# A change to a kernel

A Trainium2 kernel in raw Bass. Each change is traced through the code before it is run; then its result is given, and at the end why.

## The inputs

From the reference program:

~~~python
D_MODEL = 2048
BATCH = 1
SEQ = 1024
DEPTH = 1
CHUNK = 64
EPS = 1e-6
S5_WIDTH = D_MODEL // 2
S5_GROUP = 16
S5_GROUPS = S5_WIDTH // S5_GROUP
S5_STATE = 64
S5_DT_MIN = 1e-3
S5_DT_MAX = 1e-1
RET_HEADS = 8
RET_WIDTH = D_MODEL // 2
RET_V_HEAD = RET_WIDTH // RET_HEADS
RET_QK_HEAD = RET_V_HEAD // 2
RET_QK = RET_HEADS * RET_QK_HEAD
ROPE_BASE = 10000.0
COL_SIZES = (S5_WIDTH, S5_WIDTH, RET_QK, RET_QK, RET_WIDTH, RET_WIDTH, D_MODEL, D_MODEL)
IN_COLS = 2 * S5_WIDTH + 2 * RET_QK + 2 * RET_WIDTH + 2 * D_MODEL
SPLIT_IDX = (S5_WIDTH,
             2 * S5_WIDTH,
             2 * S5_WIDTH + RET_QK,
             2 * S5_WIDTH + 2 * RET_QK,
             2 * S5_WIDTH + 2 * RET_QK + RET_WIDTH,
             2 * S5_WIDTH + 2 * RET_QK + 2 * RET_WIDTH,
             2 * S5_WIDTH + 2 * RET_QK + 2 * RET_WIDTH + D_MODEL)
kernel_name = "hybrid_s5_retention_gated_block"
_drawn_inputs = setup_inputs
def setup_inputs(seed: int = 0) -> dict:
    key = jax.random.key(seed)
    ks = jax.random.split(key, 20)
    f32 = jnp.float32
    nrm = lambda k, s: jax.random.normal(k, s, f32)
    x = nrm(ks[0], (BATCH, SEQ, D_MODEL))
    norm_pre = 1.0 + 0.01 * nrm(ks[1], (DEPTH, D_MODEL))
    w_in = nrm(ks[2], (DEPTH, D_MODEL, IN_COLS)) * D_MODEL ** -0.5
    lam_re = -0.5 + 0.01 * nrm(ks[3], (DEPTH, S5_GROUPS, S5_STATE))
    lam_im = (math.pi * jnp.arange(S5_STATE, dtype=f32))[None, None, :] + 0.01 * nrm(ks[4], (DEPTH, S5_GROUPS, S5_STATE))
    log_step = jax.random.uniform(ks[5], (DEPTH, S5_GROUPS), f32, math.log(S5_DT_MIN), math.log(S5_DT_MAX))
    s5_b_re = nrm(ks[6], (DEPTH, S5_GROUPS, S5_STATE, S5_GROUP)) * (2 * S5_GROUP) ** -0.5
    s5_b_im = nrm(ks[7], (DEPTH, S5_GROUPS, S5_STATE, S5_GROUP)) * (2 * S5_GROUP) ** -0.5
    s5_c_re = nrm(ks[8], (DEPTH, S5_GROUPS, S5_GROUP, S5_STATE)) * (2 * S5_STATE) ** -0.5
    s5_c_im = nrm(ks[9], (DEPTH, S5_GROUPS, S5_GROUP, S5_STATE)) * (2 * S5_STATE) ** -0.5
    s5_d = nrm(ks[10], (DEPTH, S5_WIDTH))
    w_glu = nrm(ks[11], (DEPTH, S5_WIDTH, S5_WIDTH)) * S5_WIDTH ** -0.5
    b_glu = 0.01 * nrm(ks[12], (DEPTH, S5_WIDTH))
    w_proj_s5 = nrm(ks[13], (DEPTH, S5_WIDTH, D_MODEL)) * S5_WIDTH ** -0.5
    w_proj_ret = nrm(ks[14], (DEPTH, RET_WIDTH, D_MODEL)) * RET_WIDTH ** -0.5
    w_out = nrm(ks[15], (DEPTH, D_MODEL, D_MODEL)) * D_MODEL ** -0.5
    norm_post = 1.0 + 0.01 * nrm(ks[16], (DEPTH, D_MODEL))
    return {"x": x, "norm_pre": norm_pre, "w_in": w_in, "lam_re": lam_re, "lam_im": lam_im,
            "log_step": log_step, "s5_b_re": s5_b_re, "s5_b_im": s5_b_im, "s5_c_re": s5_c_re,
            "s5_c_im": s5_c_im, "s5_d": s5_d, "w_glu": w_glu, "b_glu": b_glu,
            "w_proj_s5": w_proj_s5, "w_proj_ret": w_proj_ret, "w_out": w_out, "norm_post": norm_post}
def setup_inputs(seed=0):
    import zlib
    import numpy as np
    out = dict(_drawn_inputs(seed))
    spreads = {}
    factors = {'norm_pre': 10.707,
     'lam_re': 64.0,
     'lam_im': 17.397,
     'log_step': 18.164,
     's5_b_re': 34.561,
     's5_b_im': 33.483,
     's5_c_re': 34.828,
     's5_c_im': 35.524,
     'b_glu': 28.37,
     'norm_post': 46.858}
    for name, (base, spread) in spreads.items():
        noise = np.random.default_rng([zlib.crc32(name.encode()), seed]).standard_normal(out[name].shape)
        drawn = base * np.exp(spread * noise) if base else spread * noise
        out[name] = __import__('jax').numpy.asarray(drawn.astype(out[name].dtype))
    for name, factor in factors.items():
        out[name] = (out[name] * factor).astype(out[name].dtype)
    return out
~~~

## The kernel

This version passes the check below. Parts that the changes do not touch are left out, as marked.

~~~python
import math
from contextlib import ExitStack
import numpy as np
import concourse.bass as bass
from concourse import mybir
F32 = mybir.dt.float32
F32R = mybir.dt.float32r
I32 = mybir.dt.int32
ALU = mybir.AluOpType
ACT = mybir.ActivationFunctionType
AX_X = mybir.AxisListType.X
P = 128
D_MODEL = 2048
# ... lines 14 to 17 left out
GROUP = 16
GROUPS = S5_WIDTH // GROUP
HEADS = 8
V_HEAD = S5_WIDTH // HEADS
QK_HEAD = V_HEAD // 2
ROPE_BASE = 10000.0
HALF = SEQ // 2
COLS = 512
STEP = 8
CHUNKS = SEQ // STEP
HC = CHUNKS // 2
BLOCK = 128
BLOCKS = SEQ // BLOCK
A11, S1, S2, S4, S3, A12, A22 = range(7)
NAMES = ("u", "v", "zr", "zs", "gs0", "gs1", "qk", "glu", "gr0", "gr1",
         "ws0", "ws1", "wr0", "wr1", "out0", "out1")
TILES = (8, 8, 8, 8, 8, 8, 8, 4, 8, 8, 4, 4, 4, 4, 8, 8)
BASE = tuple(7 * sum(TILES[:g]) for g in range(len(TILES) + 1))
# ... lines 36 to 38 left out
GU, GV, GZR, GZS, GGS0, GGS1, GQK, GGLU, GGR0, GGR1, GWS0, GWS1, GWR0, GWR1, GO0, GO1 = range(16)
ROWS_OUT = (GV, GO0, GO1)
OP_BASE = {GU: 0, GO0: 56, GGLU: 112, GWS0: 140, GWR0: 168}
A21_RET = 196
OPS = 200
RING = 3
A_RING = 4
# ... lines 46 to 49 left out
def place(s):
    g = max(i for i in range(len(TILES)) if BASE[i] <= s)
    p, k = divmod(s - BASE[g], TILES[g])
    return g, p, k
def step_of(g, p, k):
    return BASE[g] + p * TILES[g] + k
def ended(s):
# ... lines 57 to 59 left out
    return (g, p) if k == TILES[g] - 1 else None
def ops_of(g):
# ... lines 62 to 67 stand in the diff
def loads_until(g, k):
    return sum(t > k for t in TILES[:g + 1])
def build_program(nc, x, xT, wstream, gain_in, gain_out, b_glu, lam_re, lam_im, log_step,
                  b_ri, b_ir, c_ri, c_ir, d_rep, signs, eye, ones, dmat, zeta, xi,
                  gdec, rope, aops, spill, vrows, turned, m1d, m2d, m3d, out):
    with ExitStack() as ctx:
        def sb(name, shape, dt=F32):
            return ctx.enter_context(nc.sbuf_tensor(name, shape, dt))
        def sem(name):
            return ctx.enter_context(nc.semaphore(name))
        bx = sb("bx", [P, 8, COLS])
        by = sb("by", [P, 8, COLS])
        bz = sb("bz", [P, 8, COLS])
        araw = sb("araw", [P, A_RING, COLS])
        a_hi = sb("a_hi", [P, RING, COLS], F32R)
        a_lo = sb("a_lo", [P, RING, COLS], F32R)
        b_hi = sb("b_hi", [P, RING, COLS], F32R)
        b_lo = sb("b_lo", [P, RING, COLS], F32R)
        keep = sb("keep", [P, 4, 4 * COLS])
        work = sb("work", [P, 23200])
        eye_sb = sb("eye_sb", [P, P])
        ones_sb = sb("ones_sb", [P, P])
# ... lines 90 to 92 left out
        eps_sb = sb("eps_sb", [P, 1])
# ... lines 94 to 100 left out
        psum = ctx.enter_context(nc.psum_tensor("psum", [P, 8, COLS], F32))
        def area(a, n):
            return work[:, a:a + n]
        h_t = area(0, 16384).rearrange("p (i k n) -> p i k n", i=2, k=16)
        s_buf = area(16384, 4096).rearrange("p (k n) -> p k n", k=8)
        small = area(20544, 1024)
        (lam_r, lam_i, step_sb, par_re, par_im, d_sb, s0, s1, s2, s3, s4, s5, s6, s7, s8, s9) = [
            small[:, 64 * n:64 * n + 64] for n in range(16)]
        pow_re = area(21568, 576).rearrange("p (j g) -> p j g", j=9)
        pow_im = area(22144, 576).rearrange("p (j g) -> p j g", j=9)
        window = area(0, 8192).rearrange("p (g i h) -> p g i h", g=GROUPS, i=STEP)
        def by_gh(a):
            return area(a, 1024).rearrange("p (g h) -> p g h", g=GROUPS)
# ... lines 114 to 120 stand in the diff
        m3_tmp = area(18496, 1024).rearrange("p (g t h) -> p g t h", g=8, t=STEP)
# ... lines 122 to 148 left out
        m_t = area(0, 16384).rearrange("p (i k n) -> p i k n", i=2, k=16)
        gate = area(16384, 4096).rearrange("p (s n) -> p s n", s=2)
        def s_out(half):
            return area(20480, 2048) if half else area(16384, 2048)
        o_row = area(0, 16384).rearrange("p (i n) -> p i n", i=8)
        gain_row = area(16384, 2048)
# ... lines 155 to 164 stand in the diff
        a_loaded = [sem(f"a_loaded{r}") for r in range(A_RING)]
# ... lines 166 to 168 left out
        head, split, summed = sem("head"), sem("split"), sem("summed")
# ... lines 170 to 174 left out
        setup_step = sem("setup_step")
# ... lines 176 to 201 left out
        gated, merge_step, state_cleared = sem("gated"), sem("merge_step"), sem("state_cleared")
# ... lines 203 to 213 left out
        def by_step(a):
# ... lines 215 to 220 stand in the diff
        def side_banks(g):
# ... lines 222 to 232 left out
        def op_block(first, n=4):
            return aops[first:first + n].rearrange("k p m -> p k m")
# ... lines 235 to 239 left out
        def _(sp):
# ... lines 241 to 243 left out
            def load_x(q):
                i, first = q // 4, 4 * (q % 4)
                sp.dma_start(h_t[:, i, first:first + 4, :], xT[16 * i + first:16 * i + first + 4].rearrange("k p m -> p k m")
                             ).then_inc(x_loaded[q], 16)
            def load_b11(g, k):
                if g:
                    last = TILES[g - 1] - 1
                    sp.wait_ge(split, 2 * (step_of(g - 1, 6, min(k, last)) + 1))
                sp.dma_start(bx[:, k, :], weights(g, 0, 0, k)).then_inc(bx_loaded[k], 16)
# ... lines 253 to 257 left out
            def load_b22(g, k):
                if g:
                    last = TILES[g - 1] - 1
                    sp.wait_ge(split, 2 * (step_of(g - 1, 6, min(k, last)) + 1))
                sp.dma_start(bz[:, k, :], weights(g, 1, 1, k)).then_inc(bz_loaded[k], 16)
            def load_b21(g, k):
# ... lines 264 to 298 stand in the diff
                    dst = dst.rearrange("p (t c) -> p t c", t=STEP)
# ... lines 300 to 332 left out
            def load_qkv():
                for part, dst in ((0, q_t), (1, k_t)):
                    for a in range(4):
                        for par in range(2):
                            for two in range(2):
                                row = 32 * (2 * (a % 2) + par)
                                src = spill[4, :, 4 * part + 2 * two + a // 2, row:row + 32, :].rearrange("i p m -> p i m")
                                rows = slice(64 * par + 32 * two, 64 * par + 32 * two + 32)
                                sp.dma_start(dst[rows, a, :].rearrange("p (i m) -> p i m", i=2), src).then_inc(qkv_loaded, 16)
                sp.dma_start(v_row, vrows.rearrange("n p m -> p n m")).then_inc(qkv_loaded, 16)
                sp.dma_start(area(16384, 1024), dmat).then_inc(tables_loaded, 16)
                sp.dma_start(zeta_sb, zeta).then_inc(tables_loaded, 16)
# ... lines 345 to 373 stand in the diff
                if p == 0:
# ... lines 375 to 444 left out
                over = ended(s - 10)
                if over and GWS0 <= over[0] <= GWR1 and over[1] >= 3:
# ... lines 447 to 455 stand in the diff
                    for n in range(2):
                        sp.dma_start(x_ring[:, n, :], x[n]).then_inc(rows_loaded[n], 16)
            sp.wait_ge(split, 2 * STEPS)
# ... lines 459 to 468 left out
        def _(pool):
# ... lines 470 to 477 stand in the diff
            for t in range(STEP - 1):
# ... lines 479 to 517 left out
            for n, op in enumerate((S1, S2, S4, S3)):
                pool.wait_ge(yr_summed, n + 1)
                src = s_ret[n] if n < 3 else y_r[:, 1, 0, :]
                pool.dma_start(op_block(OP_BASE[GWR0] + 4 * op), src.rearrange("p (k m) -> p k m", k=4)).then_inc(yr_ops_stored, 16)
            pool.wait_ge(yr_ops_stored, 4 * 16)
        @block.scalar
        def _(act):
# ... lines 525 to 550 stand in the diff
                    act.wait_ge(bz_loaded[k], 16 * (2 * loads_until(g, k) - 1))
# ... lines 552 to 555 left out
                src = by if p == 4 else bz if p in (3, 5) else bx
# ... lines 557 to 564 stand in the diff
                    act.wait_ge(g_stored[1], 4 * 16)
# ... lines 566 to 682 left out
            def retain():
                act.wait_ge(kept_stored[1], store_until(GGR0, 1))
                act.wait_ge(kept_stored[2], store_until(GGR0, 2))
                for n in range(BLOCKS):
# ... lines 687 to 692 left out
                    for par in range(2):
# ... lines 694 to 696 left out
                        A.activation(o_sq[:, par], o_t[n % 2][:, par], ACT.Square).then_inc(o_squared, 1)
                    for par in range(2):
                        act.wait_ge(osum_full, 2 * n + par + 1)
                        A.activation(o_sq[:, par], psum[:, 6 + par, :].rearrange("p (a n) -> p a n", a=4), ACT.Sqrt,
                                     scale=1.0 / V_HEAD, bias=eps_sb[:, 0:1]).then_inc(ostd_ready, 1)
                act.wait_ge(z_scaled, 16)
# ... lines 703 to 708 stand in the diff
                if over == (GV, 6):
# ... lines 710 to 734 left out
        def _(dve):
            V = nc.vector
            steps = [0]
            def then(ins):
                steps[0] += 1
                ins.then_inc(setup_step, 1)
                dve.wait_ge(setup_step, steps[0])
# ... lines 742 to 746 left out
            def tt(dst, a, b, op):
                then(V.tensor_tensor(dst, a, b, op))
# ... lines 749 to 757 left out
            def exp(dst, arg, n, r, bits):
                ts(r, arg, 89.0, ALU.min, -110.0, ALU.max)
                ts(n, r, 1.0 / math.log(2.0), ALU.mult)
                rint(n, n)
                then(V.scalar_tensor_tensor(r, n, -0.693359375, r, ALU.mult, ALU.add))
                then(V.scalar_tensor_tensor(r, n, 2.12194440e-4, r, ALU.mult, ALU.add))
                poly(dst, r, [1 / 5040, 1 / 720, 1 / 120, 1 / 24, 1 / 6, 0.5, 1.0, 1.0])
                ts(n, n, 127.0, ALU.add, 0.0, ALU.max)
                ts(n, n, 255.0, ALU.min, 8388608.0, ALU.mult)
# ... lines 767 to 778 stand in the diff
                then(V.scalar_tensor_tensor(s2, s1, -half_pi[0], s4, ALU.mult, ALU.add))
                for c in half_pi[1:]:
                    then(V.scalar_tensor_tensor(s2, s1, -c, s2, ALU.mult, ALU.add))
# ... lines 782 to 792 stand in the diff
                ts(s4, s3, -1.0, ALU.mult, 1.0, ALU.add)
                tt(s8, s6, s4, ALU.mult)
                tt(s9, s7, s3, ALU.mult)
                tt(s8, s8, s9, ALU.add)
# ... lines 797 to 802 stand in the diff
                ts(s3, s1, 1.0, ALU.is_equal)
                ts(s4, s1, 2.0, ALU.is_equal)
# ... lines 805 to 833 stand in the diff
                tt(s2, s2, s3, ALU.add)
                tt(par_re, s2, s1, ALU.mult)
                tt(s2, pow_im[:, 1, :], lam_r, ALU.mult)
# ... lines 837 to 842 stand in the diff
                        then(V.tensor_copy(scan_re[rows, r, :], pow_re[rows, 8, par::2]))
                        ts(scan_im[rows, r, :], pow_im[rows, 8, par::2], -1.0 if r else 1.0, ALU.mult)
            def by_group(a):
                return a.unsqueeze(2).broadcast_to([P, GROUPS, GROUP])
            def inputs_scaled(n):
                if n == 0:
                    dve.wait_ge(params_loaded, 4 * 16)
                    then(V.tensor_scalar(cc_p, cc_p, sign_sb[:, 0:1], None, ALU.mult))
                    then(V.tensor_scalar(bb_q, bb_q, sign_sb[:, 1:2], None, ALU.mult))
                elif n == 1:
                    tt(b_tmp, bb_p, by_group(par_im), ALU.mult)
                elif n == 2:
                    tt(bb_p, bb_p, by_group(par_re), ALU.mult)
                elif n == 3:
                    tt(b_tmp2, bb_q, by_group(par_im), ALU.mult)
                elif n == 4:
                    tt(bb_p, bb_p, b_tmp2, ALU.add)
                elif n == 5:
                    tt(bb_q, bb_q, by_group(par_re), ALU.mult)
                elif n == 6:
                    tt(bb_q, bb_q, b_tmp, ALU.subtract)
                else:
                    V.memset(zeros, 0.0).then_inc(zeros_ready, 1)
            def window_part(n):
                part, what = divmod(n, 3)
                gs = slice(8 * part, 8 * part + 8)
                def pows(a):
                    return a[:, 0:8, gs][:, ::-1, :].rearrange("p i g -> p g i").unsqueeze(3).broadcast_to([P, 8, STEP, GROUP])
                def coefs(a):
                    return a[:, gs, :].unsqueeze(2).broadcast_to([P, 8, STEP, GROUP])
                if what == 0:
                    tt(window[:, gs], coefs(bb_p), pows(pow_re), ALU.mult)
                elif what == 1:
                    tt(win_tmp, coefs(bb_q), pows(pow_im), ALU.mult)
                else:
                    V.tensor_tensor(window[:, gs], window[:, gs], win_tmp, ALU.add).then_inc(window_ready, 1)
                    dve.wait_ge(window_ready, part + 1)
            def m3_part(n):
# ... lines 881 to 887 left out
                if what == 0:
# ... lines 889 to 893 left out
                    V.tensor_tensor(stage, coefs(cc_p), pows(pow_re), ALU.mult).then_inc(m3_step, 1)
                elif what == 1:
                    if part:
                        dve.wait_ge(m3_ready, part)
                    V.tensor_tensor(m3_tmp, coefs(cc_q), pows(pow_im), ALU.mult).then_inc(m3_step, 1)
                else:
# ... lines 900 to 907 stand in the diff
                dve.wait_ge(rstd_ready, i + 1)
# ... lines 909 to 916 stand in the diff
# ... lines 917 to 919 left out
                if p == 1:
                    dve.wait_ge(by_loaded[k], 16 * loads_until(g, k))
                    dve.wait_ge(split, 2 * (step_of(g, 0, k) + 1))
# ... lines 923 to 930 left out
                else:
                    dve.wait_ge(bz_loaded[k], 16 * n)
                    dve.wait_ge(split, 2 * (step_of(g, 2, k) + 1))
                    V.tensor_tensor(bx[:, k, :], bz[:, k, :], bx[:, k, :], ALU.subtract).then_inc(summed, 1)
            def rests(s):
                g, p, k = place(s)
# ... lines 937 to 943 stand in the diff
                dve.wait_ge(step_done, step_of(g, p, TILES[g] - 1) + 1)
                b = KEEP[p]
# ... lines 946 to 974 stand in the diff
# ... lines 975 to 1115 left out
            def take_rows(g, p):
                b = KEEP[p]
                i = HALF_OF[b]
                col = COLS * (2 * (g - GO0) + COL_OF[b])
                if p == 6:
                    dve.wait_ge(act_evac, 4 * g + 4)
                else:
# ... lines 1123 to 1129 stand in the diff
            def sum_rows(i):
                dve.wait_ge(out_squared, (32 - 4) + 4 * i)
                V.tensor_reduce(rstd_out[:, 4 * i:4 * i + 4], ssq[:, 4 * i:4 * i + 4, :], AX_X, ALU.add).then_inc(out_sum, 1)
# ... lines 1133 to 1146 left out
            for s in range(STEPS + TAIL):
# ... lines 1148 to 1175 left out
                over = ended(s - 7)
                if over and over[0] == GQK and over[1] >= 3:
                    rotate(over[1])
                if over and over[0] == GGLU and over[1] >= 3:
                    finish_glu(over[1])
# ... lines 1181 to 1221 stand in the diff
                if g == GQK:
# ... lines 1223 to 1254 left out
                            finish_row(n)
# ... lines 1256 to 1268 stand in the diff
                elif p == 1:
                    if g:
                        pe.wait_ge(act_evac, 4 * g)
                    else:
                        pe.wait_ge(std_ready, 2)
# ... lines 1274 to 1412 left out
            for s in range(STEPS):
# ... lines 1414 to 1418 left out
                    outputs()
# ... lines 1420 to 1425 stand in the diff
    scale = QK_HEAD ** -0.5
# ... lines 1427 to 1449 left out
    at = np.cumsum([0, S5_WIDTH, S5_WIDTH, 512, 512, S5_WIDTH, S5_WIDTH, D_MODEL, D_MODEL])
# ... lines 1451 to 1490 left out
def kernel(**inputs):
# ... lines 1492 to 1496 left out
    args["aops"] = nc.dram_tensor("aops", (OPS, P, COLS), F32, kind="Internal").ap()
    args["spill"] = nc.dram_tensor("spill", (7, 2, 8, P, COLS), F32, kind="Internal").ap()
# ... lines 1499 to 1507 left out
~~~

## The check

Each version is built for the chip and then run in the instruction-level simulator with its race detector on. The run must end, and the outputs must be finite and agree with the reference within bounds. A version can fail by a data race, a semaphore race, a deadlock, NaN or inf, wrong values, a read of memory that it has not written, or a refusal by the build. The simulator fills memory that was never written with NaN and refuses most reads of bytes that still belong to an earlier tile.

## Change 1, to the kernel above

~~~diff
--- before.py
+++ after.py
@@ -62,6 +62,15 @@
     if g < GGLU or g in (GGR0, GGR1):
         return OP_BASE[GU]
     return OP_BASE[{GGLU: GGLU, GWS0: GWS0, GWS1: GWS0, GWR0: GWR0, GWR1: GWR0, GO0: GO0, GO1: GO0}[g]]
+def h_order(i, k):
+    if i == 0:
+        return k if k < 8 else 16 + k
+    return 8 + 2 * (k % 8) + k // 8
+def s_order(g, p, k):
+    order = {S1: 0, S2: 1, S4: 2, S3: 3}[p]
+    return 8 * order + k + 1 if g == GU else 32 + 2 * order + k // 4 + 1
+def a_loads(s):
+    return (s - 7 * 8 * (1 if s < BASE[GO0] else 2)) // A_RING + 1
 def sums_before(g, p, k):
     order = {1: 0, 2: 1, 4: 2, 6: 3}
     return 4 * sum(TILES[:g]) + order[p] * TILES[g] + k
@@ -114,7 +123,7 @@
         bb_p, bb_q, b_tmp, b_tmp2, cc_p, cc_q = [by_gh(8192 + 1024 * n) for n in range(6)]
         zeros = area(10240, 1024)
         win_tmp = area(14336, 1024).rearrange("p (g i h) -> p g i h", g=8, i=STEP)
-        powers_tmp = area(14336, 1024).rearrange("p (n g) -> p n g", n=16)
+        powers_tmp = keep[:, 3, 1024:2048].rearrange("p (n g) -> p n g", n=16)
         lags = area(15360, 1024)
         m2_stage = area(16448, 4096).rearrange("p (s n) -> p s n", s=8)
         m3_stage = [area(16448 + 1024 * n, 1024).rearrange("p (g t h) -> p g t h", g=8, t=STEP) for n in range(2)]
@@ -155,10 +164,12 @@
         x_ring = area(18432, 4096).rearrange("p (s n) -> p s n", s=2)
         x_late = [by[:, 0:4, :], by[:, 4:8, :], bz[:, 0:4, :], bz[:, 4:8, :]]
         sq_ring = keep[:, 0:2, :]
-        rstd = keep[:, 2, 0:1024].rearrange("p (i n) -> p i n", i=2)
+        rstd = keep[:, 3, 0:1024].rearrange("p (i n) -> p i n", i=2)
         consts_loaded, rates_loaded, params_loaded = sem("consts_loaded"), sem("rates_loaded"), sem("params_loaded")
         x_loaded = [sem(f"x_loaded{q}") for q in range(8)]
-        squared, sums_done = sem("squared"), sem("sums_done")
+        squared, folded, sums_done = sem("squared"), sem("folded"), sem("sums_done")
+        powers_ready = sem("powers_ready")
+        s_kept = [sem(f"s_kept{n}") for n in range(2)]
         eps_ready, std_ready, rstd_ready = sem("eps_ready"), sem("std_ready"), sem("rstd_ready")
         h_ready, s_ready = sem("h_ready"), sem("s_ready")
         op_stored = [sem(f"op_stored{p}") for p in range(7)]
@@ -215,6 +226,20 @@
             return a.rearrange("p (n t c) -> p n t c", n=4, t=STEP)
         def token_as_step(a):
             return a.rearrange("p n (c t) -> p n t c", t=STEP)
+        def left(s):
+            g, p, k = place(s)
+            if g not in (GU, GO0):
+                return araw[:, s % A_RING, :]
+            whole = m_t if g == GO0 else h_t
+            if p == A11:
+                return whole[:, 0, k, :]
+            if p == A12:
+                return whole[:, 0, 8 + k, :]
+            if p == A22:
+                return whole[:, 1, 8 + k, :]
+            if p == S3:
+                return whole[:, 1, k, :]
+            return s_out(k // 4)[:, COLS * (k % 4):COLS * (k % 4) + COLS] if g == GO0 else s_buf[:, k, :]
         def main_banks(g):
             a = 4 * (g % 2)
             return psum[:, a:a + 4, :]
@@ -264,35 +289,37 @@
                 sp.wait_ge(split, 2 * (step_of(g, 4, k) + 1))
                 sp.dma_start(bz[:, k, :], weights(g, 1, 0, k)).then_inc(bz_loaded[k], 16)
             def store_ops(g, p):
-                last = g == GO0
                 for n in range(2):
                     ks = slice(4 * n, 4 * n + 4)
-                    src = h_t if not last else m_t
+                    whole = m_t if g == GO0 else h_t
                     if p in (A11, A12, A22):
                         i, first = (1, 8) if p == A22 else (0, 8 if p == A12 else 0)
-                        if not last:
-                            sp.wait_ge(h_ready, 16 * i + first + 4 * n + 4)
+                        src = whole[:, i, first + 4 * n:first + 4 * n + 4, :]
+                        if g == GU:
+                            sp.wait_ge(h_ready, h_order(i, first + 4 * n + 3) + 1)
                         else:
                             sp.wait_ge(gated, {A11: 11, A12: 15, A22: 16}[p])
-                        sp.dma_start(op_block(OP_BASE[g] + 8 * p + 4 * n), src[:, i, first + 4 * n:first + 4 * n + 4, :]
-                                     ).then_inc(op_stored[p], 16)
                     else:
-                        order = {S1: 0, S3: 1, S2: 2, S4: 3}[p]
-                        sp.wait_ge(s_ready, (8 if last else 0) + 2 * order + n + 1)
-                        if p == S3:
-                            src = src[:, 1, ks, :]
-                        elif last:
-                            src = s_out(n).rearrange("p (k m) -> p k m", k=4)
-                        else:
-                            src = s_buf[:, ks, :]
-                        sp.dma_start(op_block(OP_BASE[g] + 8 * p + 4 * n), src).then_inc(op_stored[p], 16)
+                        src = whole[:, 1, ks, :]
+                        if p != S3:
+                            src = s_out(n).rearrange("p (k m) -> p k m", k=4) if g == GO0 else s_buf[:, ks, :]
+                        sp.wait_ge(s_ready, s_order(g, p, 4 * n + 3))
+                    done = s_kept[n] if p in (S1, S2) else op_stored[p]
+                    sp.dma_start(op_block(OP_BASE[g] + 8 * p + 4 * n), src).then_inc(done, 16)
+            def ops_kept(g, p):
+                uses = 2 if g == GO0 else 1
+                if p in (S1, S2):
+                    for n in range(2):
+                        sp.wait_ge(s_kept[n], 32 * uses - (16 if p == S1 else 0))
+                else:
+                    sp.wait_ge(op_stored[p], 32 * uses)
             def load_a(s):
                 g, p, k = place(s)
                 if s >= A_RING:
                     sp.wait_ge(split, 2 * (s - A_RING + 1))
                 dst = araw[:, s % A_RING, :]
-                if g in (GU, GO0):
-                    sp.wait_ge(op_stored[p], 64 if g == GO0 else 32)
+                if g in (GV, GO1) and k == 0:
+                    ops_kept(g - 1, p)
                 if g == GGLU and p in (A11, A12, A22):
                     i, j = (1, 4 + k) if p == A22 else (0, 4 + k if p == A12 else k)
                     src = turned[8 + j].rearrange("(t q c) -> q t c", t=STEP, q=P)[:, :, HC * i:HC * i + HC]
@@ -345,29 +372,37 @@
                 sp.dma_start(xi_sb, xi).then_inc(tables_loaded, 16)
             for q in range(4):
                 load_x(q)
-            for k in range(4):
-                load_b11(0, k)
-            for q in range(4, 8):
-                load_x(q)
-            for k in range(4, 8):
-                load_b11(0, k)
+            for q in range(4):
+                load_b11(0, 2 * q)
+                load_b11(0, 2 * q + 1)
+                load_x(4 + q)
             for s in range(STEPS):
                 g, p, k = place(s)
                 at = s - BASE[g]
-                if g == GU and k == 0:
-                    store_ops(g, p)
-                if g == GO0 and k == 0 and p < 4:
-                    store_ops(g, p)
-                if g == GO0 and at == 12:
-                    for later in (A12, A22, S3):
-                        store_ops(g, later)
-                load_a(s)
+                if g in (GU, GO0):
+                    if at == 16:
+                        store_ops(g, S1)
+                    if at == 18:
+                        store_ops(g, A11)
+                    if at == 20:
+                        store_ops(g, A22)
+                    if at == 24:
+                        store_ops(g, S2)
+                    if at == 32:
+                        store_ops(g, S4)
+                    if at == 36:
+                        store_ops(g, A12)
+                    if at == 40:
+                        store_ops(g, S3)
+                else:
+                    load_a(s)
                 if s >= A_RING:
                     g4, p4, k4 = place(s - A_RING)
                     if p4 == 4:
                         load_b21(g4, k4)
                     if p4 == 6 and g4 + 1 < len(TILES):
-                        load_b11(g4 + 1, k4)
+                        if k4 < TILES[g4 + 1]:
+                            load_b11(g4 + 1, k4)
                         if k4 == TILES[g4] - 1:
                             for more in range(TILES[g4], TILES[g4 + 1]):
                                 load_b11(g4 + 1, more)
@@ -447,9 +482,8 @@
                     n = 4 * (over[0] - GWS0) + over[1] - 3 + 2
                     if n < 16:
                         load_gate(n)
-                if g == GO0 and at == 36:
-                    for p2 in (S1, S2, S4):
-                        sp.wait_ge(op_stored[p2], 64)
+                if g == GO0 and at == 44:
+                    sp.wait_ge(op_stored[S4], 64)
                     sp.dma_start(gain_row, gain_out).then_inc(gain_row_loaded, 16)
                 if g == GO1 and at == 8:
                     sp.wait_ge(op_stored[S4], 64)
@@ -470,8 +504,9 @@
             for dst, src in ((ones_sb[:, :], ones), (eye_sb[:, :], eye), (gain_sb[:, :], gain_in),
                              (bglu_sb[:, :], b_glu), (gdec_sb[:, :], gdec)):
                 pool.dma_start(dst, src).then_inc(consts_loaded, 16)
-            for p in range(7):
+            for p in (A11, S4, S3, A12, A22):
                 pool.wait_ge(op_stored[p], 32)
+            pool.wait_ge(split, 2 * BASE[GV])
             for dst, src in ((bb_p, b_ri), (bb_q, b_ir), (cc_p, c_ri), (cc_q, c_ir)):
                 pool.dma_start(dst.rearrange("p g h -> p (g h)"), src).then_inc(params_loaded, 16)
             pool.wait_ge(zeros_ready, 1)
@@ -525,26 +560,41 @@
             A = nc.scalar
             for dst, src in ((lam_r, lam_re), (lam_i, lam_im), (step_sb, log_step), (sign_sb[:, :], signs), (d_sb, d_rep)):
                 act.dma_start(dst, src).then_inc(rates_loaded, 16)
-            act.wait_ge(eps_ready, 1)
-            for q in range(8):
+            def square(q):
                 act.wait_ge(x_loaded[q], 16)
                 if q >= 2:
                     act.wait_ge(sums_done, q - 1)
                 i, first = q // 4, 4 * (q % 4)
                 A.activation(sq_ring[:, q % 2, :], h_t[:, i, first:first + 4, :].rearrange("p k m -> p (k m)"), ACT.Square
                              ).then_inc(squared, 1)
-                if q == 4:
-                    act.wait_ge(sums_done, 4)
-                    A.activation(rstd[:, 0, :], psum[:, 4, :], ACT.Sqrt, scale=1.0 / D_MODEL, bias=eps_sb[:, 0:1]).then_inc(std_ready, 1)
-            act.wait_ge(sums_done, 8)
-            A.activation(rstd[:, 1, :], psum[:, 5, :], ACT.Sqrt, scale=1.0 / D_MODEL, bias=eps_sb[:, 0:1]).then_inc(std_ready, 1)
+            def root(i):
+                act.wait_ge(sums_done, 4 * i + 4)
+                A.activation(rstd[:, i, :], psum[:, 4 + i, :], ACT.Sqrt, scale=1.0 / D_MODEL, bias=eps_sb[:, 0:1]).then_inc(std_ready, 1)
+            act.wait_ge(eps_ready, 1)
+            A.activation(rstd[:, 1, 0:1], eps_sb[:, 0:1], ACT.Sqrt)
+            for q in range(4):
+                square(q)
+            root(0)
+            square(4)
+            square(5)
             def heads(s):
                 g, p, k = place(s)
                 r = s % RING
-                act.wait_ge(a_loaded[s % A_RING], 16 * (s // A_RING + 1))
+                if g == GU:
+                    if p in (A11, A12, A22):
+                        act.wait_ge(h_ready, h_order(p == A22, k if p == A11 else 8 + k) + 1)
+                    else:
+                        act.wait_ge(s_ready, s_order(g, p, k))
+                elif g == GO0:
+                    if p in (A11, A12, A22):
+                        act.wait_ge(gated, {A11: 11, A12: 15, A22: 16}[p])
+                    else:
+                        act.wait_ge(s_ready, s_order(g, p, k))
+                else:
+                    act.wait_ge(a_loaded[s % A_RING], 16 * a_loads(s))
                 if s >= RING:
                     act.wait_ge(step_done, s - RING + 1)
-                A.activation(a_hi[:, r, :], araw[:, s % A_RING, :], ACT.Copy).then_inc(head, 1)
+                A.activation(a_hi[:, r, :], left(s), ACT.Copy).then_inc(head, 1)
                 if p == 0:
                     act.wait_ge(bx_loaded[k], 16 * loads_until(g, k))
                 elif p == 3:
@@ -557,8 +607,11 @@
                 A.activation(b_hi[:, r, :], src[:, k, :], ACT.Copy).then_inc(head, 1)
             def free(b, g):
                 if g == 0:
-                    act.wait_ge(sums_done, 8)
-                    act.wait_ge(h_ready, 32)
+                    if b < 2:
+                        act.wait_ge(sums_done, 8)
+                    if b == 3:
+                        act.wait_ge(h_ready, 32)
+                        act.wait_ge(powers_ready, 1)
                     return
                 if g == GQK and b == 1:
                     act.wait_ge(g_stored[0], 4 * 16)
@@ -703,6 +756,12 @@
             for s in range(STEPS + TAIL):
                 if s < STEPS:
                     heads(s)
+                if s == 0:
+                    square(6)
+                if s == 1:
+                    square(7)
+                if s == 2:
+                    root(1)
                 over = ended(s - 3)
                 if over and over[1] in (0, 1, 2, 6):
                     evacuate(*over)
@@ -767,12 +826,10 @@
                 then(V.tensor_copy(bits.bitcast(I32), n))
                 tt(dst, dst, bits, ALU.mult)
             def magnitudes():
-                dve.wait_ge(rates_loaded, 5 * 16)
-                exp(s0, step_sb, s1, s2, s3)
                 tt(s4, lam_r, s0, ALU.mult)
                 exp(par_re, s4, s1, s2, s3)
                 tt(s4, lam_i, s0, ALU.mult)
-            def angles():
+            def quarter_turns():
                 ts(s1, s4, 2.0 / math.pi, ALU.mult)
                 rint(s1, s1)
                 half_pi = [1.5703125, 4.8351287841796875e-4, -3.1385570764541626e-7, 6.077100506506192e-11]
@@ -782,11 +839,13 @@
                 ts(s3, s1, 0.25, ALU.mult, -0.375, ALU.add)
                 rint(s3, s3)
                 then(V.scalar_tensor_tensor(s1, s3, -4.0, s1, ALU.mult, ALU.add))
+            def sines():
                 tt(s5, s2, s2, ALU.mult)
                 poly(s6, s5, [2.7557319e-6, -1.98412698e-4, 8.33333333e-3, -1.66666667e-1, 1.0])
                 tt(s6, s6, s2, ALU.mult)
+            def cosines():
                 poly(s7, s5, [2.48015873e-5, -1.38888889e-3, 4.16666667e-2, -0.5, 1.0])
-            def quadrants():
+            def swap_quadrants():
                 ts(s3, s1, 1.0, ALU.is_equal)
                 ts(s4, s1, 3.0, ALU.is_equal)
                 tt(s3, s3, s4, ALU.add)
@@ -797,6 +856,7 @@
                 tt(s7, s7, s4, ALU.mult)
                 tt(s6, s6, s3, ALU.mult)
                 tt(s7, s7, s6, ALU.add)
+            def sign_quadrants():
                 ts(s3, s1, 2.0, ALU.is_ge, -2.0, ALU.mult)
                 ts(s3, s3, 1.0, ALU.add)
                 tt(s8, s8, s3, ALU.mult)
@@ -805,29 +865,32 @@
                 tt(s3, s3, s4, ALU.add)
                 ts(s3, s3, -2.0, ALU.mult, 1.0, ALU.add)
                 tt(s7, s7, s3, ALU.mult)
-            def powers():
+            def first_powers():
+                dve.wait_ge(h_ready, 32)
                 then(V.memset(pow_re[:, 0, :], 1.0))
                 then(V.memset(pow_im[:, 0, :], 0.0))
                 tt(pow_im[:, 1, :], par_re, s8, ALU.mult)
                 tt(pow_re[:, 1, :], par_re, s7, ALU.mult)
-                for m in (1, 2, 4):
-                    re_m = pow_re[:, m:m + 1, :].broadcast_to([P, m, GROUPS])
-                    im_m = pow_im[:, m:m + 1, :].broadcast_to([P, m, GROUPS])
-                    p_rr, p_ii, p_ri, p_ir = [powers_tmp[:, 4 * n:4 * n + m, :] for n in range(4)]
-                    V.tensor_tensor(p_rr, pow_re[:, 1:1 + m, :], re_m, ALU.mult).then_inc(setup_step, 1)
-                    V.tensor_tensor(p_ii, pow_im[:, 1:1 + m, :], im_m, ALU.mult).then_inc(setup_step, 1)
-                    V.tensor_tensor(p_ri, pow_re[:, 1:1 + m, :], im_m, ALU.mult).then_inc(setup_step, 1)
-                    V.tensor_tensor(p_ir, pow_im[:, 1:1 + m, :], re_m, ALU.mult).then_inc(setup_step, 1)
-                    steps[0] += 4
-                    dve.wait_ge(setup_step, steps[0])
-                    V.tensor_tensor(pow_re[:, m + 1:2 * m + 1, :], p_rr, p_ii, ALU.subtract).then_inc(setup_step, 1)
-                    steps[0] += 1
-                    tt(pow_im[:, m + 1:2 * m + 1, :], p_ri, p_ir, ALU.add)
-            def factors():
+            def more_powers(m):
+                re_m = pow_re[:, m:m + 1, :].broadcast_to([P, m, GROUPS])
+                im_m = pow_im[:, m:m + 1, :].broadcast_to([P, m, GROUPS])
+                p_rr, p_ii, p_ri, p_ir = [powers_tmp[:, 4 * n:4 * n + m, :] for n in range(4)]
+                V.tensor_tensor(p_rr, pow_re[:, 1:1 + m, :], re_m, ALU.mult).then_inc(setup_step, 1)
+                V.tensor_tensor(p_ii, pow_im[:, 1:1 + m, :], im_m, ALU.mult).then_inc(setup_step, 1)
+                V.tensor_tensor(p_ri, pow_re[:, 1:1 + m, :], im_m, ALU.mult).then_inc(setup_step, 1)
+                V.tensor_tensor(p_ir, pow_im[:, 1:1 + m, :], re_m, ALU.mult).then_inc(setup_step, 1)
+                steps[0] += 4
+                dve.wait_ge(setup_step, steps[0])
+                V.tensor_tensor(pow_re[:, m + 1:2 * m + 1, :], p_rr, p_ii, ALU.subtract).then_inc(setup_step, 1)
+                steps[0] += 1
+                tt(pow_im[:, m + 1:2 * m + 1, :], p_ri, p_ir, ALU.add)
+            def inverse_rates():
                 tt(s1, lam_r, lam_r, ALU.mult)
                 tt(s2, lam_i, lam_i, ALU.mult)
                 tt(s1, s1, s2, ALU.add)
-                then(V.reciprocal(s1, s1))
+                V.reciprocal(s1, s1).then_inc(powers_ready, 1)
+                dve.wait_ge(powers_ready, 1)
+            def factors():
                 ts(s0, pow_re[:, 1, :], -1.0, ALU.add)
                 tt(s2, s0, lam_r, ALU.mult)
                 tt(s3, pow_im[:, 1, :], lam_i, ALU.mult)
@@ -837,6 +900,7 @@
                 tt(s3, s0, lam_i, ALU.mult)
                 tt(s2, s2, s3, ALU.subtract)
                 tt(par_im, s2, s1, ALU.mult)
+            def scan_factors():
                 for par in range(2):
                     rows = slice(64 * par, 64 * par + 64)
                     for r in range(2):
@@ -900,8 +964,16 @@
                     dve.wait_ge(m3_step, 2 * part + 2)
                     V.tensor_tensor(stage, stage, m3_tmp, ALU.subtract).then_inc(m3_ready, 1)
             V.memset(eps_sb[:, :], EPS).then_inc(eps_ready, 1)
-            magnitudes()
+            dve.wait_ge(rates_loaded, 5 * 16)
+            exp(s0, step_sb, s1, s2, s3)
             dve.wait_ge(consts_loaded, 5 * 16)
+            def fold(q):
+                dve.wait_ge(squared, q + 1)
+                V.tensor_tensor(sq_ring[:, q % 2, 0:1024], sq_ring[:, q % 2, 0:1024], sq_ring[:, q % 2, 1024:2048], ALU.add
+                                ).then_inc(folded, 1)
+                dve.wait_ge(folded, 2 * q + 1)
+                V.tensor_tensor(sq_ring[:, q % 2, 0:512], sq_ring[:, q % 2, 0:512], sq_ring[:, q % 2, 512:1024], ALU.add
+                                ).then_inc(folded, 1)
             def invert(i):
                 dve.wait_ge(std_ready, i + 1)
                 V.reciprocal(rstd[:, i, :], rstd[:, i, :]).then_inc(rstd_ready, 1)
@@ -909,8 +981,10 @@
             def scale_h(i, k):
                 V.scalar_tensor_tensor(h_t[:, i, k, :], h_t[:, i, k, :], gain_sb[:, k:k + 1], rstd[:, i, :],
                                        ALU.mult, ALU.mult).then_inc(h_ready, 1)
+            for q in range(4):
+                fold(q)
             invert(0)
-            for k in range(16):
+            for k in range(8):
                 scale_h(0, k)
             def weights_summed(s):
                 g, p, k = place(s)
@@ -937,7 +1011,7 @@
                 r = s % RING
                 src = by if p == 4 else bz if p in (3, 5) else bx
                 dve.wait_ge(head, 2 * s + 1)
-                V.tensor_tensor(a_lo[:, r, :], araw[:, s % A_RING, :], a_hi[:, r, :].bitcast(F32), ALU.subtract).then_inc(split, 1)
+                V.tensor_tensor(a_lo[:, r, :], left(s), a_hi[:, r, :].bitcast(F32), ALU.subtract).then_inc(split, 1)
                 dve.wait_ge(head, 2 * s + 2)
                 V.tensor_tensor(b_lo[:, r, :], src[:, k, :], b_hi[:, r, :].bitcast(F32), ALU.subtract).then_inc(split, 1)
             def evacuate(g, p):
@@ -946,29 +1020,37 @@
                 dve.wait_ge(act_evac, 4 * g + {3: 3, 4: 2, 5: 1}[p])
                 banks = main_banks(g) if p == 4 else side_banks(g)
                 V.tensor_tensor(kept_view(g, b), bank_view(g, banks), kept_view(g, b), ALU.add).then_inc(dve_evac, 1)
-            def left_sums(g, a, at):
-                last = g == GO0
-                for n in range(2):
-                    ks = slice(4 * n, 4 * n + 4)
-                    k2 = slice(8 + 4 * n, 12 + 4 * n)
-                    s_n = s_out(n).rearrange("p (k m) -> p k m", k=4) if last else s_buf[:, ks, :]
-                    done = 8 if last else 0
-                    stores = 64 if last else 32
-                    if at == 5 + n:
-                        if last:
-                            dve.wait_ge(gated, 16)
-                        else:
-                            dve.wait_ge(h_ready, 32)
-                        V.tensor_tensor(s_n, a[:, 1, ks, :], a[:, 1, k2, :], ALU.add).then_inc(s_ready, 1)
-                    if at == 7 + n:
-                        dve.wait_ge(s_ready, done + n + 1)
-                        V.tensor_tensor(a[:, 1, ks, :], a[:, 0, ks, :], a[:, 1, ks, :], ALU.subtract).then_inc(s_ready, 1)
-                    if at == 11 + n:
-                        dve.wait_ge(op_stored[S1], stores)
-                        V.tensor_tensor(s_n, s_n, a[:, 0, ks, :], ALU.subtract).then_inc(s_ready, 1)
-                    if at == 18 + n:
-                        dve.wait_ge(op_stored[S2], stores)
-                        V.tensor_tensor(s_n, a[:, 0, k2, :], s_n, ALU.subtract).then_inc(s_ready, 1)
+            def sum_h(p, k):
+                a11, a12, a21, a22 = h_t[:, 0, k, :], h_t[:, 0, 8 + k, :], h_t[:, 1, k, :], h_t[:, 1, 8 + k, :]
+                if p == S1:
+                    dve.wait_ge(h_ready, h_order(1, 8 + k) + 1)
+                    V.tensor_tensor(s_buf[:, k, :], a21, a22, ALU.add).then_inc(s_ready, 1)
+                elif p == S2:
+                    dve.wait_ge(s_kept[k // 4], 16)
+                    V.tensor_tensor(s_buf[:, k, :], s_buf[:, k, :], a11, ALU.subtract).then_inc(s_ready, 1)
+                elif p == S4:
+                    dve.wait_ge(s_kept[k // 4], 32)
+                    dve.wait_ge(h_ready, h_order(0, 8 + k) + 1)
+                    V.tensor_tensor(s_buf[:, k, :], a12, s_buf[:, k, :], ALU.subtract).then_inc(s_ready, 1)
+                else:
+                    dve.wait_ge(s_ready, k + 1)
+                    V.tensor_tensor(a21, a11, a21, ALU.subtract).then_inc(s_ready, 1)
+            def sum_m(p, n):
+                ks = slice(4 * n, 4 * n + 4)
+                k2 = slice(8 + 4 * n, 12 + 4 * n)
+                s_n = s_out(n).rearrange("p (k m) -> p k m", k=4)
+                if p == S1:
+                    dve.wait_ge(gated, 16)
+                    V.tensor_tensor(s_n, m_t[:, 1, ks, :], m_t[:, 1, k2, :], ALU.add).then_inc(s_ready, 1)
+                elif p == S2:
+                    dve.wait_ge(s_kept[n], 48)
+                    V.tensor_tensor(s_n, s_n, m_t[:, 0, ks, :], ALU.subtract).then_inc(s_ready, 1)
+                elif p == S4:
+                    dve.wait_ge(s_kept[n], 64)
+                    V.tensor_tensor(s_n, m_t[:, 0, k2, :], s_n, ALU.subtract).then_inc(s_ready, 1)
+                else:
+                    dve.wait_ge(s_ready, s_order(GO0, S1, 4 * n))
+                    V.tensor_tensor(m_t[:, 1, ks, :], m_t[:, 0, ks, :], m_t[:, 1, ks, :], ALU.subtract).then_inc(s_ready, 1)
             def take_lags():
                 dve.wait_ge(lags_full, 1)
                 V.tensor_tensor(lags, lags, psum[:, 0:2, :].rearrange("p b n -> p (b n)"), ALU.add).then_inc(lags_ready, 1)
@@ -1123,7 +1205,7 @@
                     dve.wait_ge(dve_evac, 3 * g + p - 2)
                 if g == GO0 and p == 3:
                     dve.wait_ge(gain_row_loaded, 16)
-                    for op in range(7):
+                    for op in (A11, S4, S3, A12, A22):
                         dve.wait_ge(op_stored[op], 64)
                 V.tensor_tensor(o_row[:, 4 * i:4 * i + 4, col:col + COLS], kept_4(b),
                                 gain_row[:, col:col + COLS].unsqueeze(1).broadcast_to([P, 4, COLS]), ALU.mult).then_inc(gained, 1)
@@ -1181,41 +1263,72 @@
                 over = ended(s - 5)
                 if over and GWS0 <= over[0] <= GWR1 and over[1] >= 3:
                     merge(*over)
-                if over and over[0] >= GO0 and over[1] >= 3:
+                if over and over[0] == GO1 and over[1] >= 3:
                     take_rows(*over)
+                if g == GO1 and 1 <= at < 5:
+                    take_rows(GO0, at + 2)
                 if g == GU:
+                    if at == 3:
+                        invert(1)
+                    if 4 <= at < 12:
+                        scale_h(1, at - 4)
+                        scale_h(1, at + 4)
+                        sum_h(S1, at - 4)
+                    if 14 <= at < 22:
+                        sum_h(S2, at - 14)
+                    if 22 <= at < 30:
+                        scale_h(0, at - 14)
+                        sum_h(S4, at - 22)
+                    if 30 <= at < 38:
+                        sum_h(S3, at - 30)
+                    if at == 38:
+                        magnitudes()
+                    if at == 42:
+                        quarter_turns()
+                    if at == 44:
+                        sines()
+                    if at == 46:
+                        cosines()
+                    if at == 48:
+                        swap_quadrants()
+                    if at == 50:
+                        sign_quadrants()
+                    if at == 52:
+                        first_powers()
+                        more_powers(1)
+                    if at == 54:
+                        more_powers(2)
+                if g == GO0:
+                    if at in (5, 6):
+                        sum_m(S1, at - 5)
+                    if at in (14, 18):
+                        sum_m(S2, (at - 14) // 4)
+                    if at in (22, 26):
+                        sum_m(S4, (at - 22) // 4)
+                    if at in (28, 30):
+                        sum_m(S3, (at - 28) // 2)
+                if g == GV:
                     if at == 0:
-                        invert(1)
-                    if 1 <= at <= 4:
-                        for n in range(4 * at - 4, 4 * at):
-                            scale_h(1, n)
-                    left_sums(GU, h_t, at)
-                if g == GO0:
-                    left_sums(GO0, m_t, at)
-                if g == GV:
+                        more_powers(4)
                     if at == 2:
-                        angles()
+                        inverse_rates()
                     if at == 4:
-                        quadrants()
+                        factors()
                     if at == 6:
-                        for op in range(7):
-                            dve.wait_ge(op_stored[op], 32)
-                        powers()
-                    if at == 8:
-                        factors()
-                    if 9 <= at < 17:
-                        inputs_scaled(at - 9)
-                    if 20 <= at < 44:
-                        window_part(at - 20)
-                    if at == 45:
+                        scan_factors()
+                    if 8 <= at < 16:
+                        inputs_scaled(at - 8)
+                    if 17 <= at < 53 and (at - 17) % 3 < 2:
+                        window_part((at - 17) // 3 * 2 + (at - 17) % 3)
+                    if at == 55:
                         dve.wait_ge(consts_loaded, 5 * 16)
                         tt(lags.rearrange("p (j h g) -> p j h g", j=8, h=GROUP),
                            eye_sb[:, P - GROUP:P].unsqueeze(1).unsqueeze(3).broadcast_to([P, 8, GROUP, 8]),
                            d_sb.rearrange("p (j g) -> p j g", j=8).unsqueeze(2).broadcast_to([P, 8, GROUP, 8]), ALU.mult)
                 if g == GZR:
-                    if 4 <= at < 28:
-                        m3_part(at - 4)
-                    if at == 30:
+                    if 4 <= at < 40 and (at - 4) % 3 < 2:
+                        m3_part((at - 4) // 3 * 2 + (at - 4) % 3)
+                    if at == 41:
                         dve.wait_ge(m1_stored, 15 * 16)
                         V.memset(state[:, 0], 0.0).then_inc(scan_done, 1)
                         V.memset(ret_state[:, :, :], 0.0).then_inc(state_cleared, 1)
@@ -1256,13 +1369,19 @@
         @block.tensor
         def _(pe):
             T = nc.tensor
+            def sum_squares(q):
+                if q < 4:
+                    pe.wait_ge(folded, 2 * q + 2)
+                    T.matmul(psum[:, 4, :], ones_sb[:, :], sq_ring[:, q % 2, 0:COLS], start=(q == 0), stop=(q == 3)).then_inc(sums_done, 1)
+                else:
+                    pe.wait_ge(squared, q + 1)
+                    for n in range(4):
+                        done = T.matmul(psum[:, 5, :], ones_sb[:, :], sq_ring[:, q % 2, COLS * n:COLS * n + COLS],
+                                        start=(q == 4 and n == 0), stop=(q == 7 and n == 3))
+                    done.then_inc(sums_done, 1)
             pe.wait_ge(consts_loaded, 5 * 16)
-            for q in range(8):
-                pe.wait_ge(squared, q + 1)
-                for n in range(4):
-                    done = T.matmul(psum[:, 4 + q // 4, :], ones_sb[:, :], sq_ring[:, q % 2, COLS * n:COLS * n + COLS],
-                                    start=(q % 4 == 0 and n == 0), stop=(q % 4 == 3 and n == 3))
-                done.then_inc(sums_done, 1)
+            for q in range(6):
+                sum_squares(q)
             def banks_free(g, p):
                 if p == 0 and g:
                     pe.wait_ge(dve_evac, 3 * g)
@@ -1420,6 +1539,8 @@
                 if s == BASE[GGR1]:
                     retain()
                 multiply(s)
+                if s in (0, 1):
+                    sum_squares(6 + s)
 def retention_tables():
     log_g = np.log1p(-np.exp2(-5.0 - np.arange(HEADS)))
     idx = np.arange(BLOCK)
~~~

### Trace

1. Hunks in order.
- `h_order`, `s_order`, `a_loads`: wait values for `h_ready`, `s_ready`, `a_loaded`.
- `powers_tmp` moves to `keep[:, 3, 1024:2048]`, `rstd` to `keep[:, 3, 0:1024]`. New semaphores: `folded`, `powers_ready`, `s_kept[0..1]`.
- `left(s)`: GU and GO0 read `h_t`, `m_t`, `s_buf`, `s_out` in place of `araw`.
- SP: stores at 16, 18, 20, 24, 32, 36, 40; no `load_a` in GU and GO0; `ops_kept`; a guard on `load_b11`; gain row at 44.
- Pool: shorter op list plus `split`.
- ACT: split-up squares, new `heads` waits, new `free`.
- DVE: folds, `sum_h`, `sum_m`, setup spread out, `take_rows(GO0, ...)` moved into GO1.
- PE: `sum_squares`, with 6 and 7 after `multiply(0)` and `multiply(1)`.

2. Start-up. ACT squares q into `sq_ring[q % 2]`. For q<4 DVE folds 2048 to 1024 to 512 columns, with `dve.wait_ge(folded, 2 * q + 1)` between; PE waits `2*q+2`. Square 2 waits `sums_done` 1, so slot 0 is free. `root(0)` needs 4 sums, then `invert(0)` and eight `scale_h`. PE does q=4,5, then `multiply(0)`, then q=6. ACT issues `square(6)` after `heads(0)`, `square(7)` after `heads(1)`, `root(1)` after `heads(2)`. Can that be circular? `multiply(0)` needs only the heads and splits of step 0, and DVE first waits for `std_ready` 2 at loop 3. No cycle.

3. Bank 5 keeps its group open across `multiply(0)` and `multiply(1)`. GU main banks are 0 to 3, and the Trainium skill's PSUM page says a first matmul clears bits only in its own bank. Only q=4,n=0 starts bank 5. p==1 waits `std_ready` 2, after both roots have read. Closed.

4. `h_ready` order. The prologue gives 1..8. Loop 4+j scales (1,j), then (1,8+j): indices 8+2j and 9+2j, the formula. Loops 22..29 scale (0,8..15): indices 24..31, also the formula. `sum_h(S1,0)` waits for 10, covering both inputs, at loop 4; the last is at loop 11. Closed.

5. `s_ready` in GU: S1 1..8 (loops 4..11), S2 9..16 (14..21), S4 17..24 (22..29), S3 25..32 (30..37). First uses are steps 8, 16, 24, 32, so each is produced two to four loops early. `s_order` gives 1, 9, 17, 25 for k=0.

6. Overwrites of `s_buf`. S2 k=0 at loop 14 follows step 8, whose ACT read DVE already awaited through `head`; DVE's own read is covered by the chain `split`, `step_done`, `head`. It also waits `s_kept[0]` 16, from an SP store at SP loop 16. Does SP reach 16 while DVE stands at 14? Without `load_a`, printed SP waits first touch `split` at `load_b21`, loop 36. The S1 store needs `s_ready` 4 and 8, done by DVE loop 11. S4 at DVE loop 22 needs the S2 store at SP 24: `s_ready` 12 and 16, done by loop 21; stores 18 and 20 need `h_ready` at most 24, done by 11. Hidden SP loads between are not printed.

7. Can S1 and S2 completions mix on `s_kept`? The S2 store waits `s_ready` 12, and DVE produces that half only after `s_kept[0]` reached 16. The other half is alike. No mixing.

8. GO0. Counts start at 32: S1 33,34 (loops 5,6), S2 35,36 (14,18), S4 37,38 (22,26), S3 39,40 (28,30). Uses: 8/12, 16/20, 24/28, 32/36. `s_out(0)` is rewritten at 14 after steps 8..11, `s_out(1)` at 18 after 12..15. `s_kept` thresholds 48 and 64 match the third and fourth DMA. Closed.

9. `a_loads`. BASE[GO0] is 7*92=644, GO1 begins at 700. s=56 gives 1; s=643 gives 147; s=703 gives 148, the same slot 3. s=700 gives 148, and slot 0 last had 640: 147. Exact. GV's S1 waits 16 and S2 32; GO1's wait 48 and 64.

10. Gain row over `s_out(0)`. SP waits only `op_stored[S4]` at 44, but compute reads of S4 steps also matter. At loop 43 `load_b21` waited for the split of step 39, beyond S4's last step 31. Closed. `x_ring` loads come at GO1 loop 8 or later, after `load_a` waits.

11. `keep`. ACT's `free(3, 0)` waits `powers_ready`, raised at GV loop 2 (s=58). ACT evacuates (GU,6) at s=58 after `heads(58)`, so DVE reaches `inverse_rates`. If an earlier product wrote b=3 this would hang; `KEEP` is left out. The DVE counts {5:1, 4:2, 3:3} say ACT products 0,1,2 start the areas finished by 5,4,3, leaving p=6 its own area. Area 2 no longer holds `rstd`. Consistent.

12. Setup work. `more_powers(4)` at GV 0 ends in `tt`, before `powers_ready`. `s0` is computed in the prologue and first rewritten in `factors`; `s1` from `inverse_rates` survives until `factors`. Window parts: loops 17..51 give 0..23; m3 parts 4..38 give 0..23. Pool writes 8192..14335 only after five op stores and `split` 112, so no `h_t` reader remains; the window follows `params_loaded`. PE and Pool consumers of `window_ready` and `m3_ready` are unseen; a PE wait placed before GV loop 51 could hang.

13. `load_b11` guard: going from 8 to 4 tiles loads only k 0..3; from 4 to 8, `more` loads 4..7. The count is `loads_until` exactly. The old line also loaded k 4..7 there, an excess over the constant; the guard removes the excess.

14. `take_rows(GO0, 3..6)` at GO1 loops 1..4. `o_row` covers `m_t`; all GO0 splits and the five source stores are complete. `act_evac` for p=6 comes at ACT s=702, needed at DVE s=704. GO1's first keep write is at ACT s=710. Does an ACT square of GO0 rows wait for `gained` earlier? Those lines are left out; an unchanged ACT wait around s=682 would stop `heads` and hang DVE short of s=701. Nothing printed shows its place.

15. Every printed dependency closes. The riskiest new access is the in-place `s_buf` rewrite, closed by `dve.wait_ge(s_kept[k // 4], 16)` with the `head` waits. The remaining danger is a hang in an unseen ACT or PE wait after the delayed rows or window. The forecast is a pass.

Verdict before the run: it passes the check (chance of passing: 72 in 100).

### Result

The version passed the check. It also gave the right result on a Trainium2 chip.

## Why change 1 passed

A near version failed with a data race:

~~~text
RaceCondition: Single-core race (core 0)
READ(bx) without proper synchronization with prior op WRITE(bx) that updates bx_loaded4 to 192, but this READ only waited on bx_loaded4 >= 176. The prior op is SDMA packets on HWDGE queue of SP (qSPDynamicHW) engines 0,1,2,3,4,5,6,7,8,9,10,11,12,13,14,15 (#1103 on engine 0).
Prior Instruction I-2208 :  SP DMACopy wait:S[split]>=1288 out=[dt.float32@bx_set+2048:[[4096, 128], [1, 512]]] in=[dt.float32@in_wstream_set+24379392:[[512, 128], [1, 512]]] queue=qSPDynamicHW mode=Copy oob_is_err=True cce_op=AluOpType.bypass single_packet=False ant_dge_precooked=True  update:S[bx_loaded4]+=16
[cut]
~~~

From that version to this one:

~~~diff
--- before.py
+++ after.py
@@ -402,5 +402,6 @@
                         load_b21(g4, k4)
                     if p4 == 6 and g4 + 1 < len(TILES):
-                        load_b11(g4 + 1, k4)
+                        if k4 < TILES[g4 + 1]:
+                            load_b11(g4 + 1, k4)
                         if k4 == TILES[g4] - 1:
                             for more in range(TILES[g4], TILES[g4 + 1]):
~~~

The place that could most easily have broken is the refill of `bx` where a product with 8 tiles is followed by one with 4. The readers' count is `loads_until`, which counts a tile index k only for products with more than k tiles. The guard `if k4 < TILES[g4 + 1]:` keeps the loads equal to it.

The near version lacks the guard. `load_b11` then also ran for k 4 to 7 before GGLU and before GWS0. Seven products up to GQK, then GGR0, GGR1 and GO0, give 10 proper loads of k = 4. Two extra make 12, and 12 × 16 = 192, the value in the message. The named write fits: offset 2048 is k = 4, and `split` >= 1288 is 2 × 644, the wait of `load_b11(GO0, 4)`.

The rule comes from the code: a counting wait alone protects a read only if every increment that can land before the load it waits for is one the reader counts. The kernel before change 1 has the same unguarded line and passes the check. There, the `heads` of GO0 also waited on `a_loaded`, for a load that SP issued after the `bx` load. Change 1 takes that wait out of GO0, which likely is why the excess count was reported only then.

The message's 176 is 16 × 11, one load short of the named write. It equals GO1's threshold for k = 4, while GO0's is 160; it is also the count just before GO0's own load. The reading instruction is not printed, so whether the read is one of GO0 or of GO1 is not pinned. Both thresholds lie below 192. The chip run was of the passing version; the near version on a chip is not run.

The trace in hindsight. The forecast was right. Step 13 decided it: the guard makes the loads "`loads_until` exactly", and it named the excess of k 4 to 7 that the near version shows. The recounts of steps 4, 5, 6, 8, 9, 10 and 12 hold. Step 11 rested on the left-out `KEEP`; step 12 left the consumers of `window_ready` and `m3_ready` open; step 14 left a possible ACT wait on `gained` open; step 6 allowed for hidden SP loads. The pass and the right chip result settle that none of these hangs or spoils the output, though not by which hidden line.

To carry over. When loads for the next product are issued from the current product's tile loop and their tile counts differ, count the increments per tile index across each transition and compare them with the formula that the readers wait on.
